# A change to a kernel

A Trainium2 kernel in Tile. Each change is traced through the code before it is run; then its result is given, and at the end why.

## The inputs

From the reference program:

~~~python
D_MODEL = 1024
BATCH = 1
SEQ = 1024
DEPTH = 1
DEC_BATCH = 8
DEC_SEQ = 1
PAST_LEN = 2048
PAGE_SIZE = 128
HEAD_DIM = 64
HEADS_PER_GROUP = 4
DIL_GROUPS = ((128, 1), (512, 4), (2048, 16))
N_ATTN_HEADS = HEADS_PER_GROUP * len(DIL_GROUPS)
QKV_W = N_ATTN_HEADS * HEAD_DIM
ATTN_OUT = HEADS_PER_GROUP * HEAD_DIM
Q_BLOCK = 128
NUM_BUCKETS = 32
MAX_DISTANCE = 2048
D_INNER = 2 * D_MODEL
SSD_HEAD_DIM = 64
SSD_HEADS = D_INNER // SSD_HEAD_DIM
SSD_GROUPS = 8
D_STATE = 128
D_CONV = 4
CONV_DIM = D_INNER + 2 * SSD_GROUPS * D_STATE
SSD_CHUNK = 128
D_FF = 4 * D_MODEL
EPS = 1e-6
N_IN = 3 * QKV_W + D_INNER + CONV_DIM + SSD_HEADS + 2 * D_MODEL
kernel_name = 'hybrid_dilated_attn_ssd_decoder_step'
~~~

The reference program's inputs, by name, type and shape:

~~~text
x_prompt: float32 [1, 1024, 1024]
x_sample: float32 [8, 1, 1024]
cache_kv_g0: float32 [1, 8, 128, 2, 4, 64]
cache_kv_g1: float32 [1, 8, 512, 2, 4, 64]
cache_kv_g2: float32 [1, 8, 2048, 2, 4, 64]
state_ssm: float32 [1, 8, 32, 64, 128]
state_conv: float32 [1, 8, 3, 4096]
c_prompt: float32 [1, 1024]
c_sample: float32 [8, 1024]
rel_bias: float32 [32, 12]
w_ada: float32 [1, 1024, 6144]
b_ada: float32 [1, 6144]
norm1_g: float32 [1, 1024]
norm2_g: float32 [1, 1024]
w_in: float32 [1, 1024, 10528]
conv_w: float32 [1, 4, 4096]
conv_b: float32 [1, 4096]
dt_bias: float32 [1, 32]
a_log: float32 [1, 32]
d_skip: float32 [1, 32]
ssd_norm_g: float32 [1, 2048]
w_o_attn: float32 [1, 256, 1024]
w_o_ssd: float32 [1, 2048, 1024]
w_out: float32 [1, 1024, 1024]
w_up: float32 [1, 1024, 4096]
w_down: float32 [1, 4096, 1024]
final_g: float32 [1024]
~~~

## The kernel

This version passes the check below. Parts that the changes do not touch are left out, as marked.

~~~python
import math
from contextlib import ExitStack
import concourse.bass as bass
import concourse.tile as tile
from concourse import mybir
F32 = mybir.dt.float32
F32R = mybir.dt.float32r
I32 = mybir.dt.int32
AF = mybir.ActivationFunctionType
OP = mybir.AluOpType
AX = mybir.AxisListType
PSUM = bass.MemoryType.PSUM
DRAM = bass.MemoryType.DRAM
D = 1024
S = 1024
NB = 8
NT = S + NB
CH = [(0, 384), (384, 384), (768, 264)]
GROUPS = [(128, 1), (512, 4), (2048, 16)]
EPS = 1e-6
CKB = (19, 10)
Q_C, K_C, V_C, Z_C, X_C, B_C, C_C, DT_C, GA_C, GS_C = (
    0, 768, 1536, 2304, 4352, 6400, 7424, 8448, 8480, 9504)
R_BADA, R_N1, R_N2, R_CB, R_SG = 0, 48, 56, 64, 96
def dap(src, offset, ap):
    return bass.AP(tensor=src.tensor, offset=src.offset + offset, ap=ap)
def trunk(tc, I, O):
    nc = tc.nc
    ctx = ExitStack()
    with ctx:
        _trunk(ctx, tc, nc, I, O)
def _trunk(ctx, tc, nc, I, O):
    V, A, P, T = nc.vector, nc.scalar, nc.gpsimd, nc.tensor
    dma = nc.sync.dma_start
    ctx.enter_context(tc.manual_schedule(engines={mybir.EngineType.PE}))
    consts = ctx.enter_context(tc.tile_pool(name="consts", bufs=1))
    dram = ctx.enter_context(tc.tile_pool(name="dram", bufs=1, space=DRAM))
    psum = ctx.enter_context(tc.tile_pool(name="psum", bufs=1, space=PSUM))
    wp = ctx.enter_context(tc.tile_pool(name="wp", bufs=1))
    hp_ = ctx.enter_context(tc.tile_pool(name="hp", bufs=1))
    def ps_mm():
        return psum.tile([128, 512], F32, name="mm", tag="mm", bufs=3)
    def ps_():
        return psum.tile([128, 512], F32, name="ps", tag="ps", bufs=5)
    def h_tiles(halo=0):
        return tuple([[hp_.tile([128, nt + (halo if ci else 0)], F32R, name=p, tag=f"{p}{ci}", bufs=8)
                       for ci, (_, nt) in enumerate(CH)] for _ in range(8)] for p in ('hh', 'hl'))
    def chs(t):
        return [t[:, t0:t0 + nt] for t0, nt in CH]
# ... lines 50 to 54 left out
    def load_raw(src, r0, kt, c0, n, pool=None, bufs=None):
        if not pool:
            raws.append(raws.pop(0))
            pool, bufs = raws[-1]
        raw = pool.tile([128, 512], F32, name="wraw", tag="wraw", bufs=bufs)
        raw = raw[:, :kt * n].rearrange("p (a b) -> p a b", a=kt)
        cols = src.shape[1]
        lastw[0] = dma(raw, dap(src, r0 * cols + c0, [[cols, 128], [128 * cols, kt], [1, n]]))
        return raw
    def load_w(src, r0, kt, c0, n, side=False, into=None, raw=None):
# ... lines 65 to 68 left out
        elif side:
            hi = wp.tile([128, 256], F32R, name="shi", tag="shi", bufs=2)
            lo = wp.tile([128, 256], F32R, name="slo", tag="slo", bufs=2)
        else:
            hi = wp.tile([128, 512], F32R, name="whi", tag="whi", bufs=4)
            lo = wp.tile([128, 512], F32R, name="wlo", tag="wlo", bufs=4)
        hi, lo = (x[:, :kt * n].rearrange("p (a b) -> p a b", a=kt) for x in (hi, lo))
        A.copy(hi, raw)
        P.tensor_tensor(lo, raw, hi, op=OP.subtract)
        return hi, lo
    class Dense:
        def __init__(self, src, r0, c0, n, x, evac, pre=None, halo=0):
            self.a = (src, r0, c0, n, x, evac, pre)
            self.halo = halo
            self.units = self.raw = None
        def fetch(self, kt=4):
            if self.raw is None:
                src, r0, c0, n, x, *_ = self.a
                nk = self.nk = len(x[0]) if isinstance(x, tuple) else 8
                self.kt = kt
                self.raw = [load_raw(src, r0 + 128 * k, min(kt, nk - k), c0, n) for k in range(0, nk, kt)]
        def load(self, into=None, kt=4):
            if self.units is None:
                self.fetch(kt)
                src, r0, c0, n, *_ = self.a
                self.units = [None] * self.nk
                for i, raw in enumerate(self.raw):
                    k = i * self.kt
                    u = min(self.kt, self.nk - k)
                    hi, lo = load_w(src, 0, u, c0, n, into=into[i] if into else None, raw=raw)
                    self.units[k:k + u] = [(hi[:, i, :], lo[:, i, :]) for i in range(u)]
# ... lines 100 to 124 left out
    def rest(n):
        t = clock[0] + n
        while clock[0] < t:
            yield 'wait'
    def pump(n):
        done = 0
        while n > 0:
            for g in list(sides):
                r = next(g, 'end')
                if r == 'end':
                    sides.remove(g)
                if r != 'wait':
                    break
            else:
                return done
            n -= 1
            done += 1
        return done
    def drain():
        while sides:
            clock[0] += 1
            pump(2)
    nxt = []
    def run(jobs, pace=0.0, after=None, ahead=1):
        credit = 0.0
        jobs = list(jobs)
        for i, job in enumerate(jobs):
            job.load()
# ... lines 153 to 163 left out
                pump(k)
    cst = consts.tile([128, 257], F32, name="cst")
    dma(cst, I['c_masks'])
    ident, tri, ones = cst[:, :128], cst[:, 128:256], cst[:, 256:]
    vecT = consts.tile([128, 112], F32, name="vecT")
    cwT = consts.tile([128, 4, 32], F32, name="cwT")
    mod = consts.tile([128, 48, 9], F32, name="mod")
    cT = consts.tile([128, 8, 9], F32, name="cT")
    A1 = consts.tile([128, 8, 9], F32, name="A1")
    dtk = consts.tile([128, 9, 32], F32, name="dtk")
    acs = consts.tile([128, 8, 32], F32, name="acs")
    dcy = consts.tile([128, 8, 32], F32, name="dcy")
    cdk = consts.tile([128, 8, 32], F32, name="cdk")
    dsel = consts.tile([128, 16, 17], F32, name="dsel")
    att_d = dram.tile([3, 2, NT, 132], F32, name="att_d")
    xT_d = dram.tile([8, 128, NT], F32, name="xT_d")
    rep1_d = dram.tile([12, 384], F32, name="rep1_d")
    rep_d = dram.tile([12, 128, 384], F32, name="rep_d")
    qkv_d = dram.tile([3, 8, 768], F32, name="qkv_d")
    bc_d = dram.tile([8, 2, 8, 128], F32, name="bc_d")
    ac_d = dram.tile([2, 32, 1024], F32, name="ac_d")
    HALO = 4
    hx_ = h_tiles(HALO)
    hh, hl = hx_
    h_ = tuple([[t[:, HALO if ci else 0:] for ci, t in enumerate(r)] for r in x] for x in hx_)
    def rsqrt_cols(y, v, t):
        V.tensor_scalar(y.bitcast(I32), v.bitcast(I32), -0.5, 1597463007.0, op0=OP.mult, op1=OP.add)
        for _ in range(3):
            V.tensor_tensor(t, v, y, op=OP.mult)
            V.scalar_tensor_tensor(t, t, -0.5, y, op0=OP.mult, op1=OP.mult)
            V.scalar_tensor_tensor(y, t, 1.5, y, op0=OP.add, op1=OP.mult)
    class Mod:
        def __init__(self, q, pool, bufs):
            self.q, self.pool, self.bufs = q, pool, bufs
            self.r = {}
        def raw(self, k):
            if k < 8:
                r = self.r[k] = self.pool.tile([128, 2048], F32, name="wada", tag="wada", bufs=self.bufs)
                lastw[0] = dma(r, dap(w_ada, 128 * k * 6 * D + 2048 * self.q, [[6 * D, 128], [1, 2048]]))
        def steps(self, slow=False):
# ... lines 204 to 220 left out
            m = self.pool.tile([128, 512], F32, name="m4", tag="m4", bufs=1)
# ... lines 222 to 226 left out
            for i in range(4):
                T.transpose(pt[:, i * 128:(i + 1) * 128], m[:, i * 128:(i + 1) * 128], ident)
            f0 = 16 * self.q
            V.tensor_tensor(mod[:, f0:f0 + 16, :].rearrange("p (j i) c -> p j i c", i=4),
                            pt.rearrange("p (i j c) -> p j i c", i=4, j=4)[:, :, :, :9],
                            vecT[:, R_BADA + f0:R_BADA + f0 + 16].rearrange("p (j i) -> p j i", i=4)[:, :, :, None]
                            .to_broadcast([128, 4, 4, 9]), op=OP.add)
            yield
    def rstd_cols(sq, scale, eps, pool):
        ps = ps_()
        for i in range(3):
            T.matmul(ps[:, i:i + 1], sq[:, i * 128:(i + 1) * 128], ones, start=True, stop=True)
        r = pool.tile([128, 3, 3], F32, name="rstd", tag="rstd", bufs=2)
        V.tensor_scalar(r[:, 1], ps[:, :3], scale, eps, op0=OP.mult, op1=OP.add)
        rsqrt_cols(r[:, 0], r[:, 1], r[:, 2])
        return r[:, 0]
    qk_cm = [tc.tile_pool(name="qka", bufs=1), tc.tile_pool(name="qkb", bufs=1, side="right")]
    qk = [qk_cm[0].__enter__(), None]
    dr_cm = tc.tile_pool(name="dr", bufs=1)
    dr = dr_cm.__enter__()
    dtraw = dr.tile([32, NT], F32, name="dtraw")
    def dt_evac(ci, t0, nt, ps):
        V.tensor_copy(dtraw[:, t0:t0 + nt], ps[:32, :nt])
    dj = Dense(w_in, 0, DT_C, 32, h_, dt_evac)
    p0_cm = tc.tile_pool(name="p0", bufs=1)
    p0 = p0_cm.__enter__()
    px_cm = tc.tile_pool(name="px", bufs=1)
    px = px_cm.__enter__()
    WADA = 4
    def xt_tile():
        return px.tile([128, 1024], F32, name="xt", tag="xt", bufs=5)
    def xT_tile(dt=F32):
        return px.tile([128, 768 if dt == F32 else 1024], dt, name="xT", tag="xT", bufs=4)
# ... lines 260 to 263 left out
    def load_x(ci):
        for j in range(3 * ci, 3 * ci + 3):
            x = xt_tile()
            if j < 8:
                dma(x, I['x_prompt'][0, j * 128:(j + 1) * 128, :])
            else:
                dma(x[:8], I['x_sample'].rearrange("b o d -> (b o) d"))
            xt.append(x)
# ... lines 272 to 280 left out
    ss = p0.tile([128, 9], F32, name="ss")
    V.memset(ss, 1.0)
    rs = p0.tile([128, 2, 9], F32, name="rs")
    load_x(0)
    next(mod0)
    th = xt_tile()[:9]
    A.activation(th, c9, AF.Tanh, scale=0.5)
    V.scalar_tensor_tensor(c9, th, 1.0, c9, op0=OP.add, op1=OP.mult)
    ps = ps_()
    for k in range(8):
        T.transpose(ps[:, k * 9:k * 9 + 9], c9[:, k * 128:(k + 1) * 128], ident[:9, :9])
    A.mul(cT, ps[:, :72].rearrange("p (k c) -> p k c", c=9), 0.5)
    ps = ps_()
    T.transpose(ps[:, :112], v1, ident[:112, :112])
    T.transpose(ps[:, 128:256], v2, ident)
    V.tensor_copy(vecT, ps[:, :112])
    A.mul(cwT, ps[:, 128:256].rearrange("p (k f) -> p k f", k=4), 0.5)
    A.mul(vecT[:, R_CB:R_CB + 32], vecT[:, R_CB:R_CB + 32], 0.5)
    xn = {}
    def make_x(ci):
# ... lines 301 to 306 left out
        c3 = slice(3 * ci, 3 * ci + 3)
        V.tensor_scalar(ss[:, c3], ss[:, c3], 1.0 / D, EPS, op0=OP.mult, op1=OP.add)
        rsqrt_cols(rs[:, 0, c3], ss[:, c3], rs[:, 1, c3])
        st = {}
        for k in range(8):
# ... lines 312 to 314 left out
            for i, j in enumerate(js):
                n = 128 if j < 8 else 8
                T.transpose(ps[:, i * 128:i * 128 + n], xt[j][:n, k * 128:(k + 1) * 128], ident[:n, :n])
            A.copy(st[k][:, k % 2, :nt], ps[:, :nt])
        yield
        rb = ps_()
        for i, j in enumerate(js):
            T.transpose(rb[:, i * 128:(i + 1) * 128], rs[:, 0, j:j + 1].to_broadcast([128, 128]), ident)
        if ci == 2:
            last = (p0.tile([128, 2048], F32, name="wada", tag="wada", bufs=WADA),
                    p0.tile([128, 512], F32, name="m4", tag="m4", bufs=1))
        for k in range(8):
            if ci < 2:
                x = p0.tile([128, nt], F32, name="xn", tag=f"xn{ci}", bufs=8)
# ... lines 329 to 336 left out
    def make_h(ci):
        t0, nt = CH[ci]
        n = min(S, t0 + nt) - t0
        for k in range(8):
            x = xn[k, ci]
            if k % 2:
                A.activation(x[:, :n], x[:, :n], AF.Identity, bias=mod[:, k, 0:1], scale=A1[:, k, 0:1])
            else:
                V.tensor_scalar(x[:, :n], x[:, :n], A1[:, k, 0:1], mod[:, k, 0:1], op0=OP.mult, op1=OP.add)
# ... lines 346 to 357 left out
    for _ in range(7):
        next(mod0)
    ckp = None
    def ck(n=384, count=0, dt=F32):
        k = int(n <= 264)
        live[k] += count
        return ckp.tile([128, (384, 264)[k]], dt, name="ck", tag=f"ck{k}", bufs=CKB[k])
    def abig():
        return at.tile([128, NT], F32, name="big", tag="big", bufs=12)
    def bias_side():
        relb = dp.tile([33, 12], F32, name="relb")
# ... lines 369 to 371 left out
        for g in range(3):
            ohs.append(dp.tile([33, 384], F32, name="oh", tag="oh", bufs=3))
            dma(ohs[g], I['c_onehot'][:, g, :])
        yield from rest(2)
        for g in range(3):
            ps = ps_()
            T.matmul(ps[:4, :384], relb[:, 4 * g:4 * g + 4], ohs[g], start=True, stop=True)
            st = dp.tile([4, 384], F32, name="rep", tag="oh2", bufs=1)
            V.tensor_copy(st, ps[:4, :384])
# ... lines 381 to 384 left out
    def attn_jobs(u, tiles):
# ... lines 386 to 388 left out
        for w, c in enumerate((Q_C, K_C, V_C)):
            def pre():
                while u > 1 and ats[u - 2] in sides:
                    clock[0] += 1
                    pump(2)
                tiles.append(qk[u % 2].tile([128, NT], F32, name="big", tag="big", bufs=3))
# ... lines 395 to 415 left out
    def attn_side(u, tiles):
# ... lines 417 to 423 left out
        bias = at.tile([128, 2, 256], F32, name="bias", tag="bias", bufs=2)
# ... lines 425 to 437 left out
        def tok(j):
            kout = j == 7 if g == 0 else (j % 2 == 1 if g == 1 else True)
            kv = vtok[j] = at.tile([128, 2, 128], F32, name="kv", tag="kv", bufs=5)
            ps = ps_()
            T.transpose(ps[:, 128:256], vt[:, j * 128:(j + 1) * 128], ident)
            if not kout:
                A.copy(kv[:, 1, :], ps[:, 128:256])
# ... lines 445 to 455 left out
        def scores(j):
            nk = 128 * len(kbs[j])
            b0 = 128 if (g < 2 and nk == 128) else 0
            st = sts[j] = at.tile([128, 2, 256], F32, name="st", tag="st", bufs=4)
            o = os_[j] = at.tile([128, 132], F32, name="o", tag="o", bufs=4)
            lm = o[:, 128:132]
            nm = at.tile([128, 2], F32, name="nm", tag="nm", bufs=2)
# ... lines 463 to 474 left out
        def turn(j):
            ps = ps_()
            n = len(kbs[j])
            for kb in range(n):
                for hb in range(2):
                    i = 2 * kb + hb
                    T.transpose(ps[:, i * 128:(i + 1) * 128], sts[j][:, hb, kb * 128:(kb + 1) * 128], ident)
            pt = pts[j] = at.tile([128, 4, 128], F32, name="pt", tag="pt", bufs=2)
            (A.copy if j % 2 else V.tensor_copy)(pt.rearrange("p a b -> p (a b)")[:, :256 * n], ps[:, :256 * n])
# ... lines 484 to 503 left out
        for j in range(11):
# ... lines 505 to 508 left out
            if j == 0:
                row = at.tile([8, 3, 128], F32, name="row", tag="row", bufs=1)
# ... lines 511 to 524 left out
    def decode_attn(g):
# ... lines 526 to 531 left out
        row = dc.tile([8, 3, 256], F32, name="row", tag="row", bufs=1)
        dma(row.rearrange("p k c -> p (k c)"), qkv_d[g])
        bd = dc.tile([8, 4, 129], F32, name="bd", tag="bd", bufs=1)
        dma(bd, dap(rep_d, g * 4 * 128 * 384 + 127, [[384, 8], [128 * 384, 4], [1, 129]]))
        sc = dc.tile([128, 4, 8], F32, name="sc", tag="sc", bufs=1)
        for b in range(8):
            qb = dc.tile([128, 256], F32, name="qb", tag="qb", bufs=2)
            dma(qb, dap(qkv_d, (g * 8 + b) * 768, [[0, 128], [1, 256]]))
            kc = dc.tile([128, 256], F32, name="kc", tag="kc", bufs=4)
# ... lines 541 to 546 left out
        sm = dc.tile([8, 4, 129], F32, name="sm", tag="sm", bufs=1)
        so_ = dc.tile([8, 2, 132], F32, name="so_", tag="so_", bufs=1)
        tm = dc.tile([8, 4, 64], F32, name="tm", tag="tm", bufs=1)
        tv = tm.rearrange("p h d -> p (h d)")
        sn = dc.tile([8, 8], F32, name="sn", tag="sn", bufs=1)
        ps = ps_()
# ... lines 553 to 558 left out
        mx = dc.tile([8, 4], F32, name="mx8", tag="mx8", bufs=1)
        V.tensor_reduce(mx, sm, axis=AX.X, op=OP.max)
# ... lines 561 to 566 left out
        ps = ps_()
        for h in range(4):
            T.transpose(ps[:, h * 8:(h + 1) * 8], sm[:, h, :128], ident[:8, :8])
        pd = dc.tile([128, 8, 4], F32, name="pd", tag="pd", bufs=1)
# ... lines 571 to 573 left out
        def fetch(b):
            vcs[b] = dc.tile([128, 256], F32, name="vc", tag="kc", bufs=4)
            dma(vcs[b], dap(cache, b * off * 512 + 256, [[dil * 512, 128], [1, 256]]))
# ... lines 577 to 589 left out
        su = [dc.tile([128, 256], F32, name="su", tag="kc", bufs=4) for _ in range(2)]
        for i in range(2):
            (A.copy if i else V.tensor_copy)(su[i], pu[:, 256 * i:256 * i + 256])
        u8 = dc.tile([8, 4, 64], F32, name="u8", tag="u8", bufs=1)
# ... lines 594 to 602 left out
    def dt_side(dp):
        raw = dtraw
        sel = dp.tile([32, 144], F32, name="sel")
        dma(sel, I['c_sel'])
        bdt = dp.tile([128, 2, 32], F32, name="bdt")
        dma(bdt[:, 0, :], dap(I['dt_bias'], 0, [[0, 128], [1, 32]]))
        dma(bdt[:, 1, :], dap(I['a_log'], 0, [[0, 128], [1, 32]]))
        r17 = dp.tile([32, 17], F32, name="r17")
        dma(r17[:, 16:17], dap(I['d_skip'], 0, [[1, 32], [1, 1]]))
        A.activation(bdt[:, 1, :], bdt[:, 1, :], AF.Exp)
        ps = ps_()
# ... lines 614 to 616 left out
        x = dp.tile([128, 9, 32], F32, name="x")
# ... lines 618 to 621 left out
        u = dp.tile([128, 9, 32], F32, name="u")
        t = dp.tile([128, 9, 32], F32, name="t")
        t2 = dp.tile([128, 9, 32], F32, name="t2")
        p = dp.tile([128, 9, 32], F32, name="p")
        V.scalar_tensor_tensor(u, x, -1.0, x, op0=OP.mult, op1=OP.min)
        A.activation(u, u, AF.Exp)
        V.tensor_scalar(t, u, 2.0, None, op0=OP.add)
        V.reciprocal(t, t)
        V.tensor_tensor(t, t, u, op=OP.mult)
        V.tensor_tensor(t2, t, t, op=OP.mult)
# ... lines 632 to 634 left out
        V.scalar_tensor_tensor(p, p, 1.0, t, op0=OP.add, op1=OP.mult)
        V.tensor_scalar(x, x, 0.0, None, op0=OP.max)
        V.scalar_tensor_tensor(dtk, p, 2.0, x, op0=OP.mult, op1=OP.add)
# ... lines 638 to 652 left out
        es = dp.tile([8, 32], F32, name="es")
        A.activation(es, a[:8, 8, :], AF.Exp)
        yield from rest(1)
        for i in range(2):
            ar = dp.tile([32, 2, 512], F32, name="ar", tag="ar", bufs=1)
# ... lines 658 to 663 left out
        ps = ps_()
# ... lines 665 to 667 left out
        r16 = dp.tile([32, 16, 17], F32, name="r16")
# ... lines 669 to 671 left out
        ps = ps_()
        T.matmul(ps[:, :272], sel[:, :128], r16.rearrange("p i c -> p (i c)"), start=True, stop=True)
        V.tensor_copy(dsel, ps[:, :272].rearrange("p (i c) -> p i c", c=17))
        yield
    ws = I['state_ssm']
    wso = O['ssm_sample']
    cpr = O['conv_prompt'].rearrange("l b k c -> (l b k) c")
    sd = None
    sacc = []
    def acc_tiles():
        return [accp.tile([128, NT], F32, name="acc", tag="acc", bufs=8) for _ in range(8)]
    def z_jobs(gi, tl):
        jobs = []
        for t in range(2):
            tl['z'].append([None] * 3)
            def evac(ci, t0, nt, ps, t=t):
                dst = tl['z'][t][ci] = ck(nt, 1)
                th = sa.tile([128, 384], F32, name="th", tag="th", bufs=2)
                A.activation(th[:, :nt], ps[:, :nt], AF.Tanh, scale=0.5)
                V.scalar_tensor_tensor(dst[:, :nt], th[:, :nt], 1.0, ps[:, :nt], op0=OP.add, op1=OP.mult)
                tl['nz'] += 1
            jobs.append(Dense(w_in, 0, Z_C + gi * 256 + t * 128, 128, h_, evac))
        return jobs
    def x_jobs(gi, tl):
        chans = [gi * 256, gi * 256 + 128, 2048 + gi * 128, 3072 + gi * 128]
        st = {}
        def fin():
            pt = ps_()
            for i in range(4):
                T.transpose(pt[:11, i * 128:(i + 1) * 128], st['last'][:, i, :], ident)
            for p, parts in enumerate((((chans[0], 0, 256),), ((chans[2], 0, 128), (chans[3], 128, 128)))):
                t = sa.tile([11, 256], F32, name="tail", tag="tail", bufs=2)
                A.copy(t, pt[:11, p * 256:(p + 1) * 256])
                for lo, o, n in parts:
                    dma(cpr[:, lo:lo + n], t[0:3, o:o + n])
                    dma(dap(O['conv_sample'], 2 * 4096 + lo, [[3 * 4096, 8], [1, n]]), t[3:11, o:o + n])
        tl['fin'] = fin
        jobs = []
        for i, ch in enumerate(chans):
            f = ch // 128
            tl['x'].append([None] * 3)
            def evac(ci, t0, nt, ps, i=i, f=f):
# ... lines 714 to 717 left out
                acc = ck(nt, 1)
                A.activation(acc[:, :n], ps[:, x0:x0 + n], AF.Identity, bias=bias, scale=w[3])
                for k in range(3):
                    d = 3 - k
# ... lines 722 to 724 left out
                if nt > n:
                    V.scalar_tensor_tensor(acc[:, n:nt], ps[:, x0 + n:x0 + nt], w[3], cvs[:, f, :],
                                           op0=OP.mult, op1=OP.add)
                    if i == 0:
                        st['last'] = sa.tile([128, 4, 11], F32, name="last", tag="last", bufs=2)
                    A.copy(st['last'][:, i, :], ps[:, x0 + n - 3:x0 + nt])
                th = sa.tile([128, 384], F32, name="th", tag="th", bufs=2)
# ... lines 732 to 738 left out
    def ssd_sides(gi, tl):
        X, Z = tl['x'], tl['z']
        hs = slice(4 * gi, 4 * gi + 4)
        def at_(i, c):
            return X[i][c // 3][:, (c % 3) * 128:(c % 3) * 128 + 128]
        sam = slice(256, 264)
        def decode():
# ... lines 746 to 750 left out
            rb = sa.tile([11, 256], F32, name="rb", tag="tail", bufs=2)[:8].rearrange("p (k n) -> p k n", k=2)
            ps = ps_()
            T.transpose(ps[:8, 0:128], X[2][2][:, sam], ident)
            T.transpose(ps[:8, 128:256], X[3][2][:, sam], ident)
            V.tensor_copy(rb.rearrange("p k n -> p (k n)"), ps[:8, :256])
            dma(bc_d[gi].rearrange("k b n -> b k n"), rb)
            got = {}
            def load(bh):
                if bh > 3:
                    return
                bc = sd.tile([128, 2, 2, 128], F32, name="bc", tag="bc", bufs=2)
                dma(bc, dap(bc_d, gi * 2048 + bh * 256, [[0, 128], [1024, 2], [128, 2], [1, 128]]))
                hs_ = []
                for t in range(2):
                    r0 = bh * 2 * 262144 + (4 * gi + 2 * t) * 8192
                    hst = sd.tile([128, 2, 128], F32, name="hst", tag="hst", bufs=3)
                    dma(hst, dap(ws, r0, [[128, 128], [262144, 2], [1, 128]]))
                    hs_.append((r0, hst))
                got[bh] = bc, hs_
            load(0)
            yield from rest(2)
            for bh in range(4):
                load(bh + 1)
                bc, hs_ = got[bh]
                for t, (r0, hst) in enumerate(hs_):
                    ds = dsel[:, 2 * gi + t, :]
                    dx = sd.tile([128, 8], F32, name="dx", tag="dx", bufs=2)
                    xcol = X[t][2][:, 256 + 2 * bh:258 + 2 * bh]
                    V.tensor_tensor(dx[:, :2], xcol, ds[:, 2 * bh:2 * bh + 2], op=OP.mult)
                    for i in range(2):
                        tmp = sd.tile([128, 128], F32, name="tmp", tag="tmp", bufs=3)
# ... lines 782 to 790 left out
        A_, S_ = {}, {}
        D_ = {}
        def load(c):
            if c > 7:
                return
            ar = D_[c] = sd.tile([128, 4, 128], F32, name="ar", tag="ar", bufs=3)
            dma(ar, dap(ac_d, 4 * gi * 1024 + c * 128, [[0, 128], [1024, 4], [1, 128]]))
        def prep(c):
            ar = D_.pop(c)
            er = None
            if c:
                er = sd.tile([128, 2, 128], F32, name="er", tag="er", bufs=2)
# ... lines 803 to 805 left out
            pt = ps_()
            T.transpose(pt[:, 0:128], at_(0, c), ident)
            T.transpose(pt[:, 128:256], at_(1, c), ident)
            T.transpose(pt[:, 256:384], at_(2, c), ident)
            T.matmul(pt[:, 384:512], at_(2, c), at_(3, c), start=True, stop=True)
            xd = sd.tile([128, 4, 64], F32, name="xd", tag="xd", bufs=2)
            xw = sd.tile([128, 4, 64], F32, name="xw", tag="xw", bufs=2)
            bt = sd.tile([128, 128], F32, name="bt", tag="bt", bufs=2)
            cb = sd.tile([128, 128], F32, name="cb", tag="cb", bufs=1)
            V.tensor_tensor(xd, pt[:, :256].rearrange("p (h d) -> p h d", h=4),
                            dtk[:, c, hs, None].to_broadcast([128, 4, 64]), op=OP.mult)
            A.copy(bt, pt[:, 256:384])
            V.tensor_tensor(xw, pt[:, :256].rearrange("p (h d) -> p h d", h=4),
                            dcy[:, c, hs, None].to_broadcast([128, 4, 64]), op=OP.mult)
            V.tensor_tensor(cb, pt[:, 384:512], tri, op=OP.mult)
            for h in range(4):
                A.activation(ar[:, h, :], ar[:, h, :], AF.Relu, bias=acs[:, c, 4 * gi + h:4 * gi + h + 1],
                             scale=-1.0)
            A.activation(ar, ar, AF.Exp, scale=-1.0)
            P.tensor_tensor(ar, ar, cb[:, None, :].to_broadcast([128, 4, 128]), op=OP.mult)
            A_[c] = (ar, er, xd, xw, bt)
        def state(c):
            ar, er, xd, xw, bt = A_[c]
            pst = ps_()
            T.matmul(pst[:, :256], bt, xw.rearrange("p h d -> p (h d)"), start=True, stop=True)
            st = S_[c] = sd.tile([128, 256], F32, name="state", tag="state", bufs=3)
            if c:
                P.tensor_tensor(st.rearrange("p (h d) -> p h d", h=4),
                                S_[c - 1].rearrange("p (h d) -> p h d", h=4),
                                cdk[:, c, hs, None].to_broadcast([128, 4, 64]), op=OP.mult)
                V.tensor_tensor(st, pst[:, :256], st, op=OP.add)
            else:
                A.copy(st, pst[:, :256])
        def out(c):
            ar, er, xd, xw, bt = A_[c]
            py = ps_()
            if c:
                for t in range(2):
                    T.matmul(py[:, 256 + t * 128:384 + t * 128], S_[c - 1][:, t * 128:(t + 1) * 128],
                             at_(3, c), start=True, stop=True)
            for t in range(2):
                for hb in range(2):
                    T.matmul(py[hb * 64:(hb + 1) * 64, t * 128:(t + 1) * 128], xd[:, 2 * t + hb, :],
                             ar[:, 2 * t + hb, :], start=True, stop=True)
            if c:
                t1 = er.rearrange("p t l -> p (t l)")
                V.tensor_tensor(t1, py[:, 256:512], t1, op=OP.mult)
                V.tensor_tensor(t1, py[:, :256], t1, op=OP.add)
            for t in range(2):
                V.scalar_tensor_tensor(at_(t, c), at_(t, c), dsel[:, 2 * gi + t, 16:17],
                                       er[:, t, :] if c else py[:, t * 128:(t + 1) * 128],
                                       op0=OP.mult, op1=OP.add)
        sq_, rs_, hi_, lo_ = {}, {}, {}, {}
        def sums(ci):
            nt = CH[ci][1]
            sq = sq_[ci] = [sd.tile([128, 384], F32, name="sq", tag="sq", bufs=2) for _ in range(2)]
            for t in range(2):
                P.tensor_tensor(X[t][ci][:, :nt], X[t][ci][:, :nt], Z[t][ci][:, :nt], op=OP.mult)
                A.activation(sq[t][:, :nt], X[t][ci][:, :nt], AF.Square)
            V.tensor_tensor(sq[0][:, :nt], sq[0][:, :nt], sq[1][:, :nt], op=OP.add)
            if nt < 384:
                V.memset(sq[0][:, nt:], 0.0)
        def rstd(ci):
            rs_[ci] = rstd_cols(sq_[ci][0], 1.0 / 256, 4 * EPS, sd)
        def norm(ci):
            nt = CH[ci][1]
            ps = ps_()
            for i in range(3):
                T.transpose(ps[:, i * 128:(i + 1) * 128], rs_[ci][:, i:i + 1].to_broadcast([128, 128]), ident)
            for t in range(2):
                y = X[t][ci][:, :nt]
                V.scalar_tensor_tensor(y, y, vecT[:, R_SG + 2 * gi + t:R_SG + 2 * gi + t + 1],
                                       ps[:, :nt], op0=OP.mult, op1=OP.mult)
                hi_[t, ci] = ck(nt, dt=F32R)[:, :nt]
                lo_[t, ci] = ck(nt, dt=F32R)[:, :nt]
                A.copy(hi_[t, ci], y)
                P.tensor_tensor(lo_[t, ci], y, hi_[t, ci], op=OP.subtract)
        def project():
            w = {}
            def fetch(f):
                if f < 8:
                    w[f] = load_w(w_os, gi * 256, 2, f * 128, 128, side=True)
            fetch(0)
            yield from rest(1)
# ... lines 890 to 906 left out
        def chunks():
# ... lines 908 to 931 left out
            for t in range(2):
                T.transpose(ps[:, t * 128:(t + 1) * 128], S_[7][:, t * 128:(t + 1) * 128], ident)
            fin = sd.tile([128, 2, 128], F32, name="fin", tag="er", bufs=2)
            A.copy(fin, ps[:, :256].rearrange("p (t n) -> p t n", t=2))
            dma(dap(O['ssm_prompt'], 4 * gi * 8192, [[128, 128], [16384, 2], [1, 128]]), fin)
            yield
        def finish_():
            for ci in range(3):
                while tl['c'] < min(8, 3 * ci + 3) or tl['nz'] < 6 or (ci == 2 and not tl['dec']):
                    yield 'wait'
                yield from rest(1)
                sums(ci)
                yield from rest(2)
                rstd(ci)
                yield from rest(2)
                norm(ci)
                yield
            yield from project()
        return [finish_(), chunks(), decode()]
    def finish(gens):
        idle = 0
        while any(g in sides for g in gens):
            clock[0] += 1
            idle = 0 if pump(2) else idle + 1
            assert idle < 50
# ... lines 957 to 963 left out
    wt = [p0.tile([128, 2048], F32R, name="wada", tag="wada", bufs=WADA) for _ in range(2)]
    next(mod0)
    V.scalar_tensor_tensor(A1, mod[:, 8:16, :], 1.0, vecT[:, R_N1:R_N1 + 8, None].to_broadcast([128, 8, 9]),
                           op0=OP.add, op1=OP.mult)
    make_h(0)
# ... lines 969 to 973 left out
    def first_(i):
        next(gens[i])
        clock[0] += 1
# ... lines 977 to 994 left out
    at_cm = tc.tile_pool(name="at", bufs=1, side="right")
    at = at_cm.__enter__()
    dc_cm = tc.tile_pool(name="dc", bufs=1, side="right")
    dc = dc_cm.__enter__()
    qk[1] = qk_cm[1].__enter__()
    dp_cm = tc.tile_pool(name="dt", bufs=1)
    dp = dp_cm.__enter__()
    dts = dt_side(dp)
    mods = (x for q in (1, 2) for x in Mod(q, dp, 2).steps(True))
    sides.extend([dts, bias_side(), mods])
    ats = [attn_side(u, atl[u]) for u in range(6)]
# ... lines 1006 to 1013 left out
    ck_cm = tc.tile_pool(name="ck", bufs=1)
    ckp = ck_cm.__enter__()
    sa_cm = tc.tile_pool(name="sa", bufs=1)
    sa = sa_cm.__enter__()
    cvs = sa.tile([128, 32, 8], F32, name="cvs")
    def conv_side():
# ... lines 1020 to 1027 left out
        for f0 in (0, 16):
            ps = ps_()
            for i in range(16):
                f = f0 + i
                T.transpose(ps[:, i * 24:(i + 1) * 24], cs[f // 3][:24, (f % 3) * 128:(f % 3) * 128 + 128],
                            ident[:24, :24])
            pv = ps[:, :384].rearrange("p (i b k) -> p i k b", i=16, k=3)
            fs = slice(f0, f0 + 16)
            c, t = (sa.tile([128, 384], F32, name="th", tag="th", bufs=2)[:, :128]
                    .rearrange("p (i b) -> p i b", i=16) for _ in range(2))
            for k in range(3):
                V.tensor_tensor(t if k else c, pv[:, :, k, :], cwT[:, k, fs, None].to_broadcast([128, 16, 8]),
                                op=OP.mult)
                if k:
                    V.tensor_tensor(c, c, t, op=OP.add)
            V.tensor_tensor(cvs[:, fs], c, vecT[:, R_CB + f0:R_CB + f0 + 16, None].to_broadcast([128, 16, 8]),
                            op=OP.add)
            yield
# ... lines 1046 to 1053 left out
    sd_cm = tc.tile_pool(name="sd", bufs=1)
    sd = sd_cm.__enter__()
    accp = ctx.enter_context(tc.tile_pool(name="accp", bufs=1, side="right"))
    sacc.extend(acc_tiles())
# ... lines 1058 to 1067 left out
    def ga_job(f):
        def ev(ci, t0, nt, ps):
            t = tas[f, ci] = ck(nt, 1)
            A.activation(t[:, :nt], ps[:, :nt], AF.Tanh, scale=0.5)
        return Dense(w_in, 0, GA_C + f * 128, 128, h_, ev)
    def gs_job(f):
        def ev(ci, t0, nt, ps):
            t = ck(nt)
            A.activation(t[:, :nt], ps[:, :nt], AF.Tanh, scale=0.5)
            s = sacc[f][:, t0:t0 + nt]
            V.scalar_tensor_tensor(s, t[:, :nt], 1.0, s, op0=OP.add, op1=OP.mult)
        return Dense(w_in, 0, GS_C + f * 128, 128, h_, ev)
# ... lines 1080 to 1085 left out
    mg_cm = tc.tile_pool(name="mg", bufs=1)
    mg = mg_cm.__enter__()
    A2 = A1
    V.tensor_scalar(A2, mod[:, 32:40, :], 1.0, None, op0=OP.add)
    V.tensor_tensor(A2, A2, vecT[:, R_N2:R_N2 + 8, None].to_broadcast([128, 8, 9]), op=OP.mult)
    V.tensor_scalar(mod[:, 16:24, :], mod[:, 16:24, :], 0.5, None, op0=OP.mult)
    ath = [mg.tile([128, NT], F32R, name=f"ath{t}") for t in range(2)]
    atlo = [mg.tile([128, NT], F32R, name=f"atl{t}") for t in range(2)]
    at2 = tuple([chs(t) for t in x] for x in (ath, atlo))
    def merge():
        ms = {}
        def load(j):
            n = 128 if j < 8 else 8
            m = ms[j] = mg.tile([128, 3, 2, 132], F32, name="m", tag="m", bufs=3)
            dma(m[:n].rearrange("p g t c -> p (g t) c"),
                dap(att_d, j * 128 * 132, [[132, n], [NT * 132, 6], [1, 132]]))
        def weigh(j):
            n = 128 if j < 8 else 8
            m = ms[j]
            mx = mg.tile([128, 2, 2], F32, name="mx", tag="mx", bufs=2)
            e = mg.tile([128, 3, 2, 2], F32, name="e", tag="e", bufs=2)
            w = mg.tile([128, 3, 2, 2], F32, name="w", tag="w", bufs=2)
            V.tensor_tensor(mx[:n], m[:n, 0, :, 130:132], m[:n, 1, :, 130:132], op=OP.max)
            V.tensor_tensor(mx[:n], mx[:n], m[:n, 2, :, 130:132], op=OP.max)
            V.tensor_tensor(e[:n], m[:n, :, :, 130:132], mx[:n, None].to_broadcast([n, 3, 2, 2]), op=OP.subtract)
            A.activation(e[:n], e[:n], AF.Exp)
            V.tensor_tensor(w[:n], e[:n], m[:n, :, :, 128:130], op=OP.mult)
            V.tensor_tensor(mx[:n], w[:n, 0], w[:n, 1], op=OP.add)
            V.tensor_tensor(mx[:n], mx[:n], w[:n, 2], op=OP.add)
            V.reciprocal(mx[:n], mx[:n])
            V.tensor_tensor(e[:n], e[:n], mx[:n, None].to_broadcast([n, 3, 2, 2]), op=OP.mult)
            for g in range(3):
                uv = m[:n, g, :, :128].rearrange("p t (h d) -> p t h d", h=2)
                P.tensor_tensor(uv, uv, e[:n, g, :, :, None].to_broadcast([n, 2, 2, 64]), op=OP.mult)
            V.tensor_tensor(m[:n, 0, :, :128], m[:n, 0, :, :128], m[:n, 1, :, :128], op=OP.add)
            V.tensor_tensor(m[:n, 0, :, :128], m[:n, 0, :, :128], m[:n, 2, :, :128], op=OP.add)
        def turn(j):
            n = 128 if j < 8 else 8
            m = ms[j]
            ps = ps_()
            for t in range(2):
                T.transpose(ps[:, t * 128:t * 128 + n], m[:n, 0, t, :128], ident[:n, :n])
            for t in range(2):
                sl = slice(j * 128, j * 128 + n)
                A.copy(ath[t][:, sl], ps[:, t * 128:t * 128 + n])
                V.tensor_tensor(atlo[t][:, sl], ps[:, t * 128:t * 128 + n], ath[t][:, sl], op=OP.subtract)
# ... lines 1132 to 1139 left out
    def oa_job(f):
        def ev(ci, t0, nt, ps):
            t = tas[f, ci][:, :nt]
            s = sacc[f][:, t0:t0 + nt]
            V.scalar_tensor_tensor(t, t, 1.0, ps[:, :nt], op0=OP.add, op1=OP.mult)
            P.tensor_tensor(s, s, t, op=OP.add)
            A.copy(g_[0][f][ci], s)
            V.tensor_tensor(g_[1][f][ci], s, g_[0][f][ci], op=OP.subtract)
            if ci == 2:
                oa_done.append(f)
        return Dense(w_oa, 0, f * 128, 128, at2, ev)
    def add_gated(x, t0, nt, ps, gate):
        n = min(S, t0 + nt) - t0
        V.scalar_tensor_tensor(x[:, t0:t0 + n], ps[:, :n], gate[:, 0:1], x[:, t0:t0 + n],
                               op0=OP.mult, op1=OP.add)
        if nt > n:
            tm = consts.tile([128, 8], F32, name="gtmp", tag="gtmp", bufs=2)
            V.tensor_tensor(tm, ps[:, n:nt], gate[:, 1:9], op=OP.mult)
            V.tensor_tensor(x[:, S:], x[:, S:], tm, op=OP.add)
    def wo_job(f):
        def ev(ci, t0, nt, ps):
            add_gated(x1[f], t0, nt, ps, mod[:, 16 + f, :])
            sl = slice(t0, t0 + nt)
            if f == 0:
                A.activation(ssq[ci][:, :nt], x1[f][:, sl], AF.Square)
            else:
                sq = ck(nt)
                A.activation(sq[:, :nt], x1[f][:, sl], AF.Square)
                V.tensor_tensor(ssq[ci][:, :nt], ssq[ci][:, :nt], sq[:, :nt], op=OP.add)
            wo_n[ci] += 1
        return Dense(w_out, 0, f * 128, 128, lambda: g_, ev)
    def xT_side():
        for f in range(8):
            while len(oa_done) <= f:
                yield 'wait'
            yield from rest(1)
            dma(x1[f], xT_d[f])
            yield
    sides.append(merge())
    oa = [oa_job(f) for f in range(8)]
    mgs = list(sides)[-1]
    run(gs, pace=3.0)
    finish([mgs])
# ... lines 1183 to 1189 left out
    n2_cm = tc.tile_pool(name="n2", bufs=1, side="right")
    n2 = n2_cm.__enter__()
    ssq = [n2.tile([128, 384], F32, name=f"ssq{i}") for i in range(3)]
    wo_n = [0, 0, 0]
    def norm2(ci):
# ... lines 1195 to 1199 left out
        if nt < 384:
            V.memset(ssq[ci][:, nt:], 0.0)
        yield from rest(1)
        r = rstd_cols(ssq[ci], 1.0 / D, EPS, n2)
        yield from rest(1)
        ps = ps_()
        for i in range(3):
            T.transpose(ps[:, i * 128:(i + 1) * 128], r[:, i:i + 1].to_broadcast([128, 128]), ident)
        for f in range(8):
            t = n2.tile([128, 384], F32, name="ht", tag="ht", bufs=3)
            V.tensor_tensor(t[:, :nt], x1[f][:, sl], ps[:, :nt], op=OP.mult)
            A.activation(t[:, :n], t[:, :n], AF.Identity, bias=mod[:, 24 + f, 0:1], scale=A2[:, f, 0:1])
            if nt > n:
                V.tensor_tensor(t[:, n:nt], t[:, n:nt], A2[:, f, 1:9], op=OP.mult)
# ... lines 1214 to 1217 left out
    def run_by_chunk(jobs, pace, after=()):
        gens = [j.steps() for j in jobs]
        after = list(after)
        for ci in range(3):
            for i, g in enumerate(gens):
                next(g)
                if ci and after:
                    after.pop(0).load()
                clock[0] += 1
                pump(pace)
    def up_job(f, x, i):
        def ev(ci, t0, nt, ps):
            dh, dl = x[0][i], x[1][i]
            sl = slice(t0, t0 + nt)
            r = ml.tile([128, 384], F32, name="r", tag="r", bufs=3)
            A.activation(r[:, :nt], ps[:, :nt], AF.Relu)
            V.tensor_tensor(r[:, :nt], r[:, :nt], r[:, :nt], op=OP.mult)
            A.copy(dh[:, sl], r[:, :nt])
            V.tensor_tensor(dl[:, sl], r[:, :nt], dh[:, sl], op=OP.subtract)
        return Dense(w_up, 0, f * 128, 128, lambda: u_, ev)
# ... lines 1238 to 1256 left out
    ml_cm = tc.tile_pool(name="ml", bufs=1)
# ... lines 1258 to 1274 left out
    def down_job(blk, f, x):
        def ev(ci, t0, nt, ps):
            add_gated(x1[f], t0, nt, ps, mod[:, 40 + f, :])
        return Dense(w_dn, blk * 512, f * 128, 128, x, ev)
    for blk in range(8):
        x = xs[blk]
        for i, n in enumerate(("dh", "dl")):
            x[i].extend(ml.tile([128, NT], F32R, name=n, tag=n, bufs=6) for _ in range(4))
# ... lines 1283 to 1291 left out
    with tc.tile_pool(name="fn", bufs=1) as fn:
        fgb = ml.tile([128, NT], F32R, name="dh", tag="dh", bufs=6).bitcast(F32)[:, :1024]
        jk = ml.tile([128, NT], F32R, name="dl", tag="dl", bufs=6).bitcast(F32)
# ... lines 1295 to 1297 left out
        def out_rows(j):
            n = 128 if j < 8 else 8
            return n, slice(j * 128, j * 128 + n)
        def turn(j, f0, f1, ps=None, c0=0):
            n, sl = out_rows(j)
            if j not in rows:
                rows[j] = fn.tile([128, 1024], F32, name="xo", tag="xo", bufs=3)
            if ps is None:
                ps = ps_()
            for k in range(f0, f1):
                T.transpose(ps[:n, c0 + (k - f0) * 128:c0 + (k - f0 + 1) * 128], x1[k][:, sl], ident)
            def evac(acc):
                w = (f1 - f0) * 128
                A.activation(jk[:n, :w], ps[:n, c0:c0 + w], AF.Square, accum_out=acc[:n])
                V.tensor_tensor(rows[j][:n, f0 * 128:f1 * 128], ps[:n, c0:c0 + w],
                                fgb[:n, f0 * 128:f1 * 128], op=OP.mult)
            return evac
        def put(j, r):
            n, sl = out_rows(j)
            o = O['y_prompt'][0, sl, :] if j < 8 else O['y_sample'].rearrange("b o d -> (b o) d")
            if j == 7:
                A.mul(rows[j][:n], rows[j][:n], r[:n])
            else:
                V.tensor_scalar(rows[j][:n], rows[j][:n], r[:n], None, op0=OP.mult)
            dma(o, rows[j][:n])
        def final(ci):
            s2 = fn.tile([128, 6, 3], F32, name="s2", tag="s2", bufs=2)
# ... lines 1325 to 1342 left out
            if ci == 2:
                V.tensor_tensor(s2[:, 3], s2[:, 3], s2[:, 2], op=OP.add)
            V.tensor_scalar(s2[:, 3], s2[:, 3], 1.0 / D, EPS, op0=OP.mult, op1=OP.add)
            rsqrt_cols(s2[:, 4], s2[:, 3], s2[:, 5])
            for i, j in enumerate(js):
# ... lines 1348 to 1357 left out
        for ci in range(3):
# ... lines 1359 to 1366 left out
def shape_consts():
    import numpy as np
    masks = np.ones((128, 257), np.float32)
    i = np.arange(128)
    masks[:, :128] = np.eye(128)
    masks[:, 128:256] = i[:, None] <= i[None, :]
    onehot = np.zeros((33, 3, 384), np.float32)
    for g, (_, dil) in enumerate(GROUPS):
# ... lines 1375 to 1392 left out
_INS = ['x_prompt', 'x_sample', 'cache_kv_g0', 'cache_kv_g1', 'cache_kv_g2', 'state_ssm', 'state_conv',
# ... lines 1394 to 1396 left out
_OUTS = {
# ... lines 1398 to 1405 left out
def kernel(**inputs):
# ... lines 1407 to 1412 left out
    I = {n: nc.dram_tensor(n, a.shape, mybir.dt.from_np(a.dtype), kind="ExternalInput").ap()
         for n, a in arrays.items()}
    O = {n: nc.dram_tensor(n, s, F32, kind="ExternalOutput").ap() for n, s in _OUTS.items()}
# ... lines 1416 to 1420 left out
~~~

## The check

Each version is built for the chip and then run in the instruction-level simulator with its race detector on. The run must end, and the outputs must be finite and agree with the reference within bounds. A version can fail by a data race, a semaphore race, a deadlock, NaN or inf, wrong values, a read of memory that it has not written, or a refusal by the build. The simulator fills memory that was never written with NaN and refuses most reads of bytes that still belong to an earlier tile. Tile gives a tile its slot at its first write; tiles of one tag take their slots in the order in which the code first writes them, while other ready work may be reordered; a deadlock over slots is found when the kernel is built.

## Change 1, to the kernel above

~~~diff
--- before.py
+++ after.py
@@ -187,11 +187,11 @@
     hh, hl = hx_
     h_ = tuple([[t[:, HALO if ci else 0:] for ci, t in enumerate(r)] for r in x] for x in hx_)
     def rsqrt_cols(y, v, t):
-        V.tensor_scalar(y.bitcast(I32), v.bitcast(I32), -0.5, 1597463007.0, op0=OP.mult, op1=OP.add)
-        for _ in range(3):
-            V.tensor_tensor(t, v, y, op=OP.mult)
-            V.scalar_tensor_tensor(t, t, -0.5, y, op0=OP.mult, op1=OP.mult)
-            V.scalar_tensor_tensor(y, t, 1.5, y, op0=OP.add, op1=OP.mult)
+        V.memset(t, -0.5)
+        P.tensor_tensor(y, v, t, op=OP.pow)
+        V.tensor_tensor(t, v, y, op=OP.mult)
+        V.scalar_tensor_tensor(t, t, -0.5, y, op0=OP.mult, op1=OP.mult)
+        V.scalar_tensor_tensor(y, t, 1.5, y, op0=OP.add, op1=OP.mult)
     class Mod:
         def __init__(self, q, pool, bufs):
             self.q, self.pool, self.bufs = q, pool, bufs
@@ -232,14 +232,22 @@
                             vecT[:, R_BADA + f0:R_BADA + f0 + 16].rearrange("p (j i) -> p j i", i=4)[:, :, :, None]
                             .to_broadcast([128, 4, 4, 9]), op=OP.add)
             yield
-    def rstd_cols(sq, scale, eps, pool):
+    def rstd_rows(sq, scale, eps, t):
         ps = ps_()
         for i in range(3):
-            T.matmul(ps[:, i:i + 1], sq[:, i * 128:(i + 1) * 128], ones, start=True, stop=True)
-        r = pool.tile([128, 3, 3], F32, name="rstd", tag="rstd", bufs=2)
-        V.tensor_scalar(r[:, 1], ps[:, :3], scale, eps, op0=OP.mult, op1=OP.add)
+            T.matmul(ps[32 * i:32 * i + 32, :128], ones.to_broadcast([128, 32]), sq[:, i * 128:(i + 1) * 128],
+                     start=True, stop=True)
+        r = t[:96, :384].rearrange("p (k c) -> p k c", k=3)
+        V.tensor_scalar(r[:, 1], ps[:96, :128], scale, eps, op0=OP.mult, op1=OP.add)
         rsqrt_cols(r[:, 0], r[:, 1], r[:, 2])
         return r[:, 0]
+    def spread_rows(r):
+        ps = ps_()
+        for i in range(3):
+            T.matmul(ps[:, i * 128:(i + 1) * 128],
+                     ident[32 * i:32 * i + 32, 32 * i:32 * i + 1].to_broadcast([32, 128]),
+                     r[32 * i:32 * i + 32], start=True, stop=True)
+        return ps
     qk_cm = [tc.tile_pool(name="qka", bufs=1), tc.tile_pool(name="qkb", bufs=1, side="right")]
     qk = [qk_cm[0].__enter__(), None]
     dr_cm = tc.tile_pool(name="dr", bufs=1)
@@ -866,12 +874,10 @@
             if nt < 384:
                 V.memset(sq[0][:, nt:], 0.0)
         def rstd(ci):
-            rs_[ci] = rstd_cols(sq_[ci][0], 1.0 / 256, 4 * EPS, sd)
+            rs_[ci] = rstd_rows(sq_[ci][0], 1.0 / 256, 4 * EPS, sq_[ci][1])
         def norm(ci):
             nt = CH[ci][1]
-            ps = ps_()
-            for i in range(3):
-                T.transpose(ps[:, i * 128:(i + 1) * 128], rs_[ci][:, i:i + 1].to_broadcast([128, 128]), ident)
+            ps = spread_rows(rs_[ci])
             for t in range(2):
                 y = X[t][ci][:, :nt]
                 V.scalar_tensor_tensor(y, y, vecT[:, R_SG + 2 * gi + t:R_SG + 2 * gi + t + 1],
@@ -1200,11 +1206,9 @@
         if nt < 384:
             V.memset(ssq[ci][:, nt:], 0.0)
         yield from rest(1)
-        r = rstd_cols(ssq[ci], 1.0 / D, EPS, n2)
+        r = rstd_rows(ssq[ci], 1.0 / D, EPS, n2.tile([128, 384], F32, name="rstd", tag="ht", bufs=3))
         yield from rest(1)
-        ps = ps_()
-        for i in range(3):
-            T.transpose(ps[:, i * 128:(i + 1) * 128], r[:, i:i + 1].to_broadcast([128, 128]), ident)
+        ps = spread_rows(r)
         for f in range(8):
             t = n2.tile([128, 384], F32, name="ht", tag="ht", bufs=3)
             V.tensor_tensor(t[:, :nt], x1[f][:, sl], ps[:, :nt], op=OP.mult)
~~~

### Trace

1. The hunks in order.
- `rsqrt_cols`: the integer seed and three Newton rounds become `V.memset(t, -0.5)`, a GpSimd `pow` into `y`, and one Newton round. It touches all four callers: `make_x`, `final`, and both users of the rstd helper.
- `rstd_cols` becomes `rstd_rows`: three matmuls into `ps[32*i:32*i+32, :128]` of one `ps` tile. The scratch is the caller's tile `t[:96, :384]`, and tag `rstd` goes away.
- New `spread_rows`: three matmuls with K = 32, operands starting at partition `32*i`, outputs in columns `i*128` of one `ps` tile.
- `rstd(ci)`: the scratch is `sq_[ci][1]` (tag `sq`, bufs 2).
- `norm(ci)`: the transposes are replaced by `spread_rows`.
- `norm2`: the scratch is a new tile of tag `ht` (bufs 3), and the transposes are replaced by `spread_rows`.

2. `rsqrt_cols`, memory and arithmetic. Does GpSimd receive a PSUM operand? The operands are `rs` and `ss` in `p0`, `s2` in `fn`, and `r` in `sd` or `n2`, all SBUF. `t` is written by the memset before `pow` reads it. `v`, `y` and `t` are disjoint slices in each caller, for example `s2[:, 3]`, `s2[:, 4]`, `s2[:, 5]`. The Newton round gives t = v·y, then t = −0.5·v·y², then y = (t + 1.5)·y, which is the standard step. All inputs start at partition 0, so both inputs share a quadrant. `v` is positive in the printed callers, since a positive eps is added. The writes of `s2[:, 3]` in `final` are partly left out. Whether `pow` is a legal ALU op for a GpSimd `tensor_tensor`, the Trainium skill does not say. That question stays open as a possible build refusal.

3. `rstd_rows`, shapes. `ones` is `cst[:, 256:]`, shape [128, 1], broadcast to a stationary [128, 32]. For i = 0, 1, 2 the output covers partitions 0–31, 32–63 and 64–95, columns 0–127. Each element is the sum over 128 partitions of `sq[:, i*128 + c]`, repeated on 32 partitions. The operands start at SBUF partition 0 with K = 128, so the row tile is the same each time and only the column tile changes. `start=True` clears the written-bits only on the quadrant written, and nothing accumulates. The three writes sit in different quadrants of the bank, so they cannot collide. `ps[:96, :128]` is fully written before `V.tensor_scalar` reads it.

4. The tail chunk. For ci = 2, nt = 264, and `V.memset(sq[0][:, nt:], 0.0)` fills columns 264–383. The sums there are 0, v equals eps, and `pow` gives about 1000 for EPS and 500 for 4·EPS, both finite. `norm2` has the matching `V.memset(ssq[ci][:, nt:], 0.0)`.

5. Reuse of `sq_[ci][1]`. Is it read before it is written, or clobbered while live? Its last use as squares is `V.tensor_tensor(sq[0][:, :nt], sq[0][:, :nt], sq[1][:, :nt], op=OP.add)`, which comes earlier on the same tile. As scratch, columns 128–255 are written by `tensor_scalar`, columns 256–383 by the memset, and columns 0–127 by `pow`, each before its read. The unwritten columns 264–383 of ci = 2 are therefore overwritten first. For slots: `finish_` runs `sums`, `rstd`, `norm` for ci before `sums(ci + 1)`. The two `sq` slots are freed by the matmuls of `rstd_rows` and `spread_rows`, which need nothing from the next chunk. The lifetime grows, but no cycle forms within a group. `chunks` and the ordering of groups are partly left out.

6. Tag `ht` in `norm2`. The rstd tile takes one of three slots and is last read by `spread_rows`. The tiles for f = 0 and f = 1 take the other two. f = 2 needs the rstd slot, whose readers are the matmuls that f = 0 already waits on through `ps`. Within one chunk this closes. How the three `norm2` generators interleave is left out. An rstd tile held across `rest(1)` occupies one slot while the `ht` tiles of another chunk rotate through the rest. SBUF use does not grow.

7. `spread_rows`, values. The stationary operand is `ident[32*i:32*i+32, 32*i:32*i+1]` broadcast to [32, 128]. It is 1 on the first row and 0 on the other 31. So out[m, c] = r[32·i, c] for all 128 partitions m, and column i·128 + c holds the rstd of token i·128 + c, as the transposes gave. The other 31 rows are finite, so the zero weights produce no NaN. Each `start=True` clears bits over the bank but leaves data, and each matmul overwrites only its own columns.

8. `spread_rows`, bank use. `ps_()` returns one [128, 512] fp32 tile, 2048 bytes per partition, which is one bank.
- i = 0: operands on partitions 0–31, row tile 0, output bytes 0–511.
- i = 1: operands on partitions 32–63, row tile 32, output bytes 512–1023.
- i = 2: operands on partitions 64–95, row tile 64, output bytes 1024–1535.

All three write partitions 0–127, so every quadrant of the same bank. The Trainium skill, "TensorE: Matmul & The Clock Gate", states that the row position follows the operands' start partition, and that K = 32 matmuls in distinct row groups run concurrently, starting a few nanoseconds apart. Program order of start and end does not remove that overlap. The Trainium skill, "PSUM — Partial Sum Buffer", states that different row tiles may not access one bank at the same time, that software must synchronise them, and that such writes into one bank and quadrant raise the collision error from four fp32 columns up. These matmuls write 128 columns each, and disjoint columns in one bank still collide.

9. Is anything placed between the three matmuls? The loop body holds only `T.matmul`. Tile gives two TensorE instructions on one tile queue order only, with no wait. All three depend on the same last write of `r[:, 0]` and on the same `ps` slot, so they become ready together and issue back to back. The removed transposes read all 128 partitions and used the full array, which is why one bank was safe before. No printed line closes the suspicion, and it applies to every call from `norm` and `norm2`.

10. Weighing. Steps 3 to 7 close on layout, values and slots as far as the printed lines go. The GpSimd `pow` of step 2 could be refused at build and would then come first, but nothing printed shows that it is. The build might also reject the row-tile pattern itself. The conflict of steps 8 and 9 is present on every schedule and would be met at `norm(0)` of the first group. The forecast is a PSUM bank conflict between unordered TensorE writes from different row tiles.

Verdict before the run: it fails with a data race (chance of passing: 22 in 100).

### Result

The version failed with a data race.

~~~text
PsumBankConflict: PSUM bank conflict (core 0): PE WRITE(ps_5914) and the earlier PE WRITE(ps_5914) both use PSUM bank 7, partitions 0-31, and nothing orders them: the earlier instruction is PE instruction #2812 and engine PE is only synchronized with PE instructions through #2750. PSUM collision: two Tensor Engine matmuls from different row tiles (stationary operands at SBUF partitions 0 and 32, tiling mode 32x128) write the same PSUM bank quadrant (partitions 0-127 and 0-127) without ordering. The PE array runs different row tiles of one tiling mode concurrently; on trn2 this is NRT error 1004 (PSUM_COLLISION) at 4 or more fp32 columns per matmul and silently wrong sums at 1-2 columns.
Prior Instruction I-5915 :  PE Matmult wait:S[DVE_49]>=645 out=[dt.float32@ps_5914_set:[[512, 128], [1, 128]]] in=[dt.float32@sq_5579_set:[[384, 32], [1, 128]], dt.float32@cst_71_set:[[257, 32], [0, 128]]] start_tensor_calc=True stop_tensor_calc=True tile_size=(32, 128) tile_position=(0, 0) 
Current Instruction I-5916 :  PE Matmult out=[dt.float32@ps_5914_set+128:[[512, 128], [1, 128]]] in=[dt.float32@sq_5579_set+12288:[[384, 32], [1, 128]], dt.float32@cst_71_set+8256:[[257, 32], [0, 128]]] start_tensor_calc=True stop_tensor_calc=True tile_size=(32, 128) tile_position=(32, 0) 
~~~

## Trying a fix

Step 8 found it. I-5915 and I-5916 are i = 0 and i = 1 of `spread_rows`: tile positions (0, 0) and (32, 0), both writing bank 7. Offsets 12288 = 32·384 and 8256 = 32·257 + 32 confirm it. The repair needs one row tile for all three matmuls.

~~~diff
--- before.py
+++ after.py
@@ -246,6 +246,6 @@
         for i in range(3):
             T.matmul(ps[:, i * 128:(i + 1) * 128],
-                     ident[32 * i:32 * i + 32, 32 * i:32 * i + 1].to_broadcast([32, 128]),
-                     r[32 * i:32 * i + 32], start=True, stop=True)
+                     ident[:96, 32 * i:32 * i + 1].to_broadcast([96, 128]),
+                     r, start=True, stop=True)
         return ps
     qk_cm = [tc.tile_pool(name="qka", bufs=1), tc.tile_pool(name="qkb", bufs=1, side="right")]
~~~

All three operand pairs now start at partition 0 with K = 96, so the row tile is the same and queue order suffices. Column 32·i of `ident` still selects row 32·i; the other 95 rows are written and finite, so they add zeros. No tile or slot is added. Remaining risks are the held `ht` tile in `norm2`, whose interleaving is left out, and accuracy of one Newton round after `pow`; both look small. Chance of passing: 86 in 100.

The patched version passed the check.

The run confirms that the patch cures the fault: with K = 96 from partition 0, all three matmuls share one row tile, for both callers, `norm` and `norm2`. It gives up only the row tiling of `spread_rows`. The row layout, the `pow` and the scratch in tags `sq` and `ht` stay, and their values agreed within bounds together. The patched version was not run on a chip.

## Why change 1 failed

The rule that decides the case is in the Trainium skill, "PSUM — Partial Sum Buffer": matmuls from different row tiles may not write one bank and quadrant at the same time, and software must order them; disjoint columns do not help. With 128 columns each, a chip would be harmed too (not run). Before the change, the transposes read all 128 partitions from partition 0, so no second row tile existed and queue order was enough.

The trace in hindsight. Steps 8 and 9 decided it and hold: three row tiles on one bank, with nothing between the matmuls.

The first result settled the build doubts of steps 2 and 10: the build accepted the GpSimd `pow` and the row-tile pattern, and it found no slot deadlock over tags `sq` and `ht`. The patched version keeps `pow`, and its outputs agreed with the reference, so the row layout and the single Newton round were compared as a whole. The values of step 7 with K = 32 were not compared, since the patched version uses K = 96. The operand `sq_5579` in the message places the fault in a call from `norm`; that it was `norm(0)` of the first group is likely but not shown, since the message names no chunk. Steps 2, 5 and 6 rested partly on left-out lines of `final`, `chunks` and `norm2`; the passing run found no fault there.

To carry over. When a change adds matmuls with a K small enough for several row tiles, and their operands start at different SBUF partitions, check whether their outputs share a PSUM bank and quadrant. Disjoint columns and TensorE program order do not separate row tiles; a different bank or quadrant, a wait, or operands that keep all the matmuls on one row tile does.
